# A change to a kernel

A Trainium2 kernel in raw Bass. Each change is traced through the code before it is run; then its result is given, and at the end why.

## The inputs

From the reference program:

~~~python
D_MODEL = 1024
BATCH = 1
SEQ = 512
DEPTH = 1
HEAD_DIM = 64
RWKV_HEADS = 16
RWKV_DIM = RWKV_HEADS * HEAD_DIM
DECAY_LORA = 64
AAA_LORA = 64
GATE_LORA = 160
GN_EPS = HEAD_DIM * 1e-5
RWKV_IN = 3 * RWKV_DIM + DECAY_LORA + AAA_LORA + GATE_LORA
DIL_GROUPS = ((128, 1), (512, 4), (2048, 16))
HEADS_PER_GROUP = 4
ATTN_HEADS = 3 * HEADS_PER_GROUP
ATTN_DIM = ATTN_HEADS * HEAD_DIM
ATTN_OUT_DIM = HEADS_PER_GROUP * HEAD_DIM
IN_SPLITS = (RWKV_DIM, RWKV_DIM, RWKV_DIM, DECAY_LORA, AAA_LORA, GATE_LORA,
             ATTN_DIM, ATTN_DIM, ATTN_DIM, D_MODEL, D_MODEL)
N_IN = RWKV_IN + 3 * ATTN_DIM + 2 * D_MODEL
MEM_LEN = 256
XATTN_HEADS = 4
XATTN_HEAD_DIM = D_MODEL // XATTN_HEADS
FFN_DIM = 4 * D_MODEL
NORM_EPS = 1e-6
DEPTH_2 = 2
F_WIDTH = D_MODEL
F_GROUP_DIM = 128
F_GROUPS = F_WIDTH // F_GROUP_DIM
RET_HEADS = 4
RET_DK = D_MODEL // RET_HEADS
RET_DV = D_MODEL // RET_HEADS
RET_QK = RET_HEADS * RET_DK
RET_V = RET_HEADS * RET_DV
CHUNK = 128
N_MOD = 6
def setup_inputs(seed=0):
    out = dict(first_inputs(seed))
    for name, value in second_inputs(seed + 1).items():
        if name != "x":
            out[name + "_2"] = value
    return out
def setup_inputs(seed=0):
    import zlib
    import numpy as np
    out = dict(_drawn_inputs(seed))
    spreads = {}
    factors = {'norm_mix_g': 3.945,
     'w2': 3.452,
     'a0': 4.133,
     'k_k': 5.35,
     'k_a': 3.173,
     'gn_w': 8.0,
     'gn_b': 8.0,
     'norm_x_g': 8.0,
     'norm_mem_g': 8.0,
     'norm_ffn_g': 3.089,
     'norm1_g_2': 7.319,
     'norm2_g_2': 6.045,
     'conv_b_2': 6.457,
     'final_g_2': 2.843}
    for name, (base, spread) in spreads.items():
        noise = np.random.default_rng([zlib.crc32(name.encode()), seed]).standard_normal(out[name].shape)
        drawn = base * np.exp(spread * noise) if base else spread * noise
        out[name] = __import__('jax').numpy.asarray(drawn.astype(out[name].dtype))
    for name, factor in factors.items():
        out[name] = (out[name] * factor).astype(out[name].dtype)
    return out
~~~

## The kernel

This version passes the check below. Parts that the changes do not touch are left out, as marked.

~~~python
import itertools
from contextlib import ExitStack
import numpy as np
import concourse.bass as bass
from concourse import mybir
P = 128
F32 = mybir.dt.float32
F32R = mybir.dt.float32r
ALU = mybir.AluOpType
ACT = mybir.ActivationFunctionType
AX_X = mybir.AxisListType.X
D = 1024
S = 512
M = 256
KT = D // P
TC = S // P
CH = 64
# ... lines 18 to 25 left out
AHEAD = 3
# ... lines 27 to 58 left out
        self.tiles, self.stages, self.source, self.conv, self.splits, self.gates = [], {}, [], [], {}, {}
# ... lines 60 to 114 left out
    def split(self, name, buf, n, free_after, but=0):
        self.splits[name] = (len(self.conv), len(self.conv) + n)
# ... lines 117 to 119 left out
        self.splits[name] = (len(self.conv), len(self.conv) + 2 * KT)
# ... lines 121 to 123 left out
def make_plan():
    p = Plan()
    p.split("n_mix", "A1", 8, None)
    for half in range(2):
        p.plain(f"qk{half}", "w_in_attn", 0, 768 * half, 6)
        p.token_major(f"v{half}", "w_in_attn", 0, 1536 + 384 * half, 384, TC)
# ... lines 130 to 156 left out
    before = "x_out"
# ... lines 158 to 161 left out
        before = f"down{c}"
    for l in range(LAYERS):
        p.split_halves(f"n1_{l}", "A1", "up3" if l == 0 else f"ff_in{l - 1}_2")
# ... lines 165 to 178 left out
        before = f"ret_out{l}"
# ... lines 180 to 186 left out
def build_program(nc, plan, ap, out):
    tiles, stages, conv, splits = plan.tiles, plan.stages, plan.conv, plan.splits
# ... lines 189 to 202 left out
    with ctx:
# ... lines 204 to 436 left out
            late = 1 if name == "Y" and p + 1 < PAIRS else 0
            eng.wait_ge(sem("rw_made"), STEP_NO[name, p] + 1 - early + late)
        def slot_of(name, p):
            return psum[:, 3:5, :] if STEP_NO[name, p] % 2 else psum[:, 5:7, :]
        def in_columns(name, p, w):
            return slot_of(name, p)[:, :, 0:4 * w].rearrange("p b (d s) -> p b d s", s=w)
        def by_token(x):
            return x.rearrange("p d h s -> p h d s")
        def by_head(x):
            return x.rearrange("p (d r) s -> p r d s", r=2)
        HALVES = slice(0, CH), slice(CH, P)
        def state(c):
            return SC_[:, c, :] if c > 1 else NP_[:, 0, :]
        def by_chunk(a):
            return a.rearrange("p (c t) -> p c t", t=CH)
        SIDE = [(n, 0) for n in ("zw", "za", "kb")]
        for p in range(PAIRS + 1):
            for n, q in (("bo", p), ("ty", p - 1), ("ks", p + 1), ("zg", p - 1), ("kb", p + 1)):
                if 0 <= q < PAIRS:
                    SIDE.append((n, q))
        SIDE_AT = {}
        for n, key in enumerate(SIDE):
            SIDE_AT[key] = n
        def side_free(eng, name, p):
            if SIDE_AT[name, p]:
                eng.wait_ge(sem("side_emptied"), SIDE_AT[name, p])
        def side_made(eng, name, p):
            eng.wait_ge(sem("side_made"), sum(1 for n, _ in SIDE[:SIDE_AT[name, p] + 1] if n != "kb"))
        def rsqrt(n):
            return stats[:, n % 2, :]
        def beside(p):
            if p + 2 < PAIRS:
                return list(range(*stages[f"rkv{p + 2}"]))
            t = stages["gate_a"][0] + 4 * (p + 2 - PAIRS)
            return list(range(t, t + 4))
        NORMS = ["mix", "mem", "x", "ffn", "final", "n2_0", "n1_1", "n2_1", "out"]
        CLOSED = {"final": f"down{len(chunks_of(FF1)) - 1}"}
        for l in range(LAYERS):
            CLOSED[f"n2_{l}"] = f"out{l}"
            CLOSED["out" if l == LAYERS - 1 else f"n1_{l + 1}"] = f"ff_out{l}_{len(chunks_of(FF2)) - 1}"
        FULL = KT - TAIL
        def squares_before(name):
            return sum(FULL + 2 * TAIL if n in CLOSED else KT for n in NORMS[:NORMS.index(name)])
        def half_square(name, j, h):
            return squares_before(name) + FULL + TAIL * h + j - FULL
        def half_tile(name, j):
            return TAIL * list(CLOSED).index(name) + j - FULL
        LATE_AT, STAT_AT, CAST_AT = (1, 3, 5), 7, (0, 2, KT - 1)
        def half_cols(h):
            return slice(W2 * h, W2 * (h + 1))
        def late_at(name):
            return (1, 3, 4) if name == "out" else LATE_AT
        def stat_at(name):
            return 6 if name == "out" else STAT_AT
        def split_source(q, cols):
            if conv[q][3] == slice(0, S):
                return tmp[:, q % 2, cols]
            return normalised_half(q)
        def normalised_half(q):
            return banks[5 + q % 2][:, 0:W2]
        def half_bank(h):
            return banks[7 if h else 4]
# ... lines 499 to 505 stand in the diff
        REQUESTS = [(None, TC)]
        REQUESTS += [(stages["rkv0"][1] - 1, 2 * TC, 3)]
        for p in range(PAIRS):
            last = stages[f"rkv{p + 1}"][1] - 1 if p + 1 < PAIRS else stages["gate_a"][0] + 3
            REQUESTS += [(last, 2 * TC)] * (p > 0) + [(last, 2 * TC, 3)] * (p + 1 < PAIRS)
        REQUESTS += [(stages["gate_a"][1] - 1, 2 * TC)]
        REQUESTS += [(stages["mix_out"][0] + 4, M // P), (stages["mem_k"][0] + 4, TC), (stages["up0"][0] + 2, TC, 2)]
        REQUESTS += half_requests("final")
        for l in range(LAYERS):
            if l:
                REQUESTS += half_requests(f"n1_{l}")
            for hd in range(XH):
                before = f"ret_k{l}_{hd + 1}" if hd + 1 < XH else f"ret_g{l}_{hd}"
                REQUESTS += [(stages[before][1] - 1, TC, AHEAD + (hd + 1 == XH))]
            REQUESTS += half_requests(f"n2_{l}")
        REQUESTS += half_requests("out")
        POOL_FROM = 5
        LAST_INVERSE = tmp[:, 0, half_cols(0)]
        X_PARTS = [(0, 1), (1, 2), (2, 4), (4, 6), (6, 8)]
        @block.sync
        def _(sp):
            first_up = min(u for u, _, _ in tiles[stages["up0"][0]]["blocks"])
            for u in range(n_units):
                n = u - first_up - 3 - ADA_LATE
                for i in (ada_units(n) if 0 <= n < ADA_SPAN else ()):
                    if i == 0:
                        sp.wait_ge(sem("x_done"), 1)
                    if i >= 4:
                        sp.wait_ge(sem("ada_used"), i - 3)
                    sp.dma_start(ADA_W[:, i % 4, :], ap["ada"][i]).then_inc(sem(f"ada_landed{i % 4}"), 16)
                if u == 2:
                    sp.wait_ge(sem(f"ld_x{len(X_PARTS) - 1}"), 16)
                if u == 3:
                    sp.dma_start(table[:, 256:TTOTAL], ap["table"][:, 256:TTOTAL]).then_inc(sem("ld_masks"), 16)
                    sp.dma_start(DIST, ap["dist"]).then_inc(sem("ld_dist"), 16)
                k = u % RAWS
                if u >= RAWS:
                    low_made(sp, u - RAWS)
                if u == 0:
                    sp.dma_start(params[:, 0:KT], ap["params"][:, 0:KT]).then_inc(sem("ld_gain"), 16)
                sp.dma_start(w_raw[:, k, :], ap["weights"][u]).then_inc(sem(f"w_landed{k}"), 16)
                for i in ((2,), (3, 4))[u] if u < 2 else ():
                    a, b = X_PARTS[i]
                    sp.dma_start(H[:, a:b, :], ap["x"][:, a:b, :]).then_inc(sem(f"ld_x{i}"), 16)
                if u == 2:
                    sp.dma_start(table[:, 0:256], ap["table"][:, 0:256]).then_inc(sem("ld_table"), 16)
                    sp.dma_start(params[:, KT:PTOTAL], ap["params"][:, KT:PTOTAL]).then_inc(sem("ld_params"), 16)
            pieces = [(0, 0, 4), (0, 4, 8), (1, 0, 2), (1, 2, 4), (1, 4, POOL_FROM)]
            for h, j0, j1 in pieces:
                sp.wait_ge(sem("y_done"), KT * h + j1)
                sp.dma_start(out[:, j0:j1, half_cols(h)], H[:, j0:j1, half_cols(h)]).then_inc(sem("stored"), 16)
            sp.wait_ge(sem("stored"), 16 * len(pieces))
            sp.wait_ge(sem("stored_last"), 16 * 2)
        @block.gpsimd
        def _(pool):
            done = [0]
            def low_weights(end):
                for u in range(done[0], min(end, n_units)):
                    if u in BY_VECTOR:
                        continue
                    k = u % RING
                    pool.wait_ge(sem("w_high" if u else "first_high"), u + 1)
# ... lines 568 to 583 left out
            for r, (t, cols, *ahead) in enumerate(REQUESTS):
                ahead = ahead[0] if ahead else AHEAD
                low_weights(max(u for u, _, _ in tiles[t]["blocks"]) + 1 + ahead if t is not None else AHEAD)
# ... lines 587 to 597 left out
        def _(pe):
            seen = {"low": 0, "weights": 0}
            def tile(t, first_conv, n=S, only=None, half=None, norm=None, scaled=True, inside=None):
                T = tiles[t]
                if T["previous"] is not None and not only and half != 1:
                    evacuated(pe, T["previous"])
                if norm and half == 1 and not only:
                    pe.wait_ge(sem("half_taken"), half_tile(norm, t - stages[CLOSED[norm]][0]) + 1)
                cols = slice(0, n) if half is None else half_cols(half)
                late = KT if conv[first_conv][3] == half_cols(0) and half != 0 else 0
                src = acts[T["src"]] if scaled else acts["A2"]
                dst = banks[bank_of(t)]
                for i, (u, col, k) in enumerate(T["blocks"]):
                    if only is not None and i != only:
# ... lines 612 to 614 left out
                    elif u + 1 > seen["weights"]:
# ... lines 616 to 620 left out
                    elif made > seen["low"]:
# ... lines 622 to 642 left out
                    if last_block[u] == (t, i) and not last and half != 0:
                        mm.then_inc(sem("unit_used"), 1)
                if last and half != 0:
                    mm.then_inc(sem("tile_done"), 1)
                elif last and norm:
# ... lines 648 to 666 left out
                pe.wait_ge(sem("sq_used"), s)
                pe.wait_ge(sem("stats_ready"), requests[0])
                chunks, o = range(TC // 2 * h, TC // 2 * (h + 1)), half_bank(h)
                for c in chunks:
                    nc.tensor.matmul(o[:, c:c + 1], square_sum[:, c * P:(c + 1) * P], ones[:, 0:1],
                                     start=(c == chunks[0]), stop=False, skip_group_check=True)
                pe.wait_ge(sem("sq_ready"), s + 1)
                for c in chunks:
                    mm = nc.tensor.matmul(o[:, c:c + 1], squares[:, s % 2, c * P:(c + 1) * P], ones[:, 0:1],
                                          start=False, stop=True, skip_group_check=True)
                mm.then_inc(sem("sq_used"), 1)
            def sum_first_half(name):
                pe.wait_ge(sem("sq_used"), half_square(name, KT - 1, 0) + 1)
                pe.wait_ge(sem("stats_ready"), requests[0])
                for c in range(TC // 2):
                    mm = nc.tensor.matmul(half_bank(0)[:, c:c + 1], square_sum[:, c * P:(c + 1) * P], ones[:, 0:1],
                                          start=(c == 0), stop=True, skip_group_check=True)
                if name == "final":
                    pe.wait_ge(sem("scaled_sq_used"), FULL + TAIL)
                    for c in range(TC // 2):
                        mm = nc.tensor.matmul(half_bank(0)[:, TC + c:TC + c + 1], scaled_square_sum[:, c * P:(c + 1) * P],
                                              ones[:, 0:1], start=(c == 0), stop=True, skip_group_check=True)
                mm.then_inc(sem("first_half_summed"), 1)
            def sum_second_half(norm):
                sum_half(norm, 1)
                if norm == "final":
                    s = FULL + 2 * TAIL - 1
                    chunks = range(TC // 2, TC)
                    pe.wait_ge(sem("scaled_sq_used"), s)
                    for c in chunks:
                        nc.tensor.matmul(half_bank(1)[:, TC + c:TC + c + 1], scaled_square_sum[:, c * P:(c + 1) * P],
                                         ones[:, 0:1], start=(c == chunks[0]), stop=False, skip_group_check=True)
                    pe.wait_ge(sem("scaled_sq_ready"), s + 1)
                    for c in chunks:
                        mm = nc.tensor.matmul(half_bank(1)[:, TC + c:TC + c + 1], scaled_squares[:, s % 2, c * P:(c + 1) * P],
                                              ones[:, 0:1], start=False, stop=True, skip_group_check=True)
                    mm.then_inc(sem("scaled_sq_used"), 1)
            def spread_half(norm, h):
                if norm == "final":
                    pe.wait_ge(sem("both_inverses"), h + 1)
                spread(half_bank(h), W2, first=TC // 2 if norm == "final" else 0)
            def closing(name, split, norm, first=0, behind=lambda t: None):
                t0, t1 = stages[name]
                for t in range(t0 + first, t1 - TAIL):
                    tile(t, splits[split][0])
                    behind(t)
                for t in range(t1 - TAIL, t1):
                    tile(t, splits[split][0], half=0, norm=norm)
                tile(t1 - 4, splits[split][0], half=1, norm=norm)
                sum_first_half(norm)
                n = len(tiles[t1 - 3]["blocks"])
                for i in range(n):
                    if i == n - 2:
                        spread_half(norm, 0)
                    tile(t1 - 3, splits[split][0], only=i, half=1, norm=norm)
                for t in (t1 - 2, t1 - 1):
                    tile(t, splits[split][0], half=1, norm=norm)
            def opening_halves(name, split, norm):
                t0 = stages[name][0]
                for h in range(2):
                    for k in range(KT):
                        for t in range(t0, t0 + 3):
# ... lines 729 to 736 stand in the diff
                    for t in range(t0, t0 + 3):
                        tile(t, splits[split][0], only=k)
                    if k == 4:
                        pe.wait_ge(sem("sq_used"), squares_before("ffn") + KT)
                        pe.wait_ge(sem("stats_ready"), requests[0])
                        for c in range(TC):
                            mm = nc.tensor.matmul(banks[5][:, c:c + 1], square_sum[:, c * P:(c + 1) * P], ones[:, 0:1],
                                                  start=(c == 0), stop=True, skip_group_check=True)
                        mm.then_inc(sem("ffn_summed"), 1)
                    if k == 6:
                        spread(banks[4])
            def spread_residual():
                r = requests[0] - 2
                for c in range(TC):
                    mm = nc.tensor.transpose(banks[6][:, c * P:(c + 1) * P],
                                             rsqrt(r + c // 2)[:, c % 2:c % 2 + 1].to_broadcast([P, P]), ident)
                mm.then_inc(sem("residual_spread"), 1)
            def spread(bank, n=S, first=0):
                requests[0] += 1
                r = requests[0] - 1
                pe.wait_ge(sem("inverse_ready"), r + 1)
                for c in range(n // P):
                    mm = nc.tensor.transpose(bank[:, c * P:(c + 1) * P],
                                             rsqrt(r)[:, first + c:first + c + 1].to_broadcast([P, P]), ident)
                mm.then_inc(sem("spread"), 1)
            def together(ts, split):
                for k in range(len(tiles[ts[0]]["blocks"]) if ts else 0):
                    for t in ts:
                        tile(t, splits[split][0], only=k)
            def opening(name, split, count):
                together(range(stages[name][0], stages[name][0] + count), split)
            def stage(name, split, n=S, norm=None, opened=0):
                opening(name, split, opened)
                for t in range(stages[name][0] + opened, stages[name][1]):
                    tile(t, splits[split][0], n)
                if norm:
                    sum_last(norm)
                    spread(banks[4])
            def gate_tile(name, split, j, blocks=range(KT)):
                for k in blocks:
                    tile(plan.gates[name][0][j], splits[split][0], only=k)
            def gated_stage(name, one, other, done=0):
                for t in range(stages[name][0] + done, stages[name][1]):
                    tile(t, splits[one if t in plan.gates[name][0] else other][0])
            pe.wait_ge(sem("warm_ready"), 1)
            for _ in range(3):
                nc.tensor.matmul(banks[7][:], tmp[:, 0, 0:P], tmp[:, 0, :], start=True, stop=True)
            q0, n_mix = stages["qk0"][0], splits["n_mix"][0]
            def unscaled(t, blocks):
                for k in blocks:
                    tile(t, n_mix, only=k, scaled=False)
            unscaled(q0, range(0, 4))
            unscaled(q0 + 1, range(0, 2))
            unscaled(q0, range(4, 6))
            unscaled(q0 + 1, range(2, 4))
            unscaled(q0, range(6, 7))
            unscaled(q0 + 1, range(4, 6))
            unscaled(q0, range(7, KT))
            unscaled(q0 + 1, range(6, KT))
            unscaled(q0 + 2, range(0, 5))
            pe.wait_ge(sem("ld_table"), 16)
            sum_last("mix")
# ... lines 799 to 803 left out
            for ts, blocks in (((v0, v0 + 1), range(2)), ((v0 + 2, v0 + 3), range(2)), (range(*stages["v0"]), range(2, KT))):
                for k in blocks:
                    for t in ts:
                        tile(t, n_mix, only=k)
            def slot(it, part):
                for n in slot_pieces(it, part):
                    tile((NOW[0] + NOW[1])[n // KT], splits["n_mix"][0], only=n % KT)
# ... lines 811 to 852 left out
            def next_blocks(i, blocks):
                for k in blocks:
                    tile(stages["rkv1"][0] + i, splits["n_mix"][0], only=k)
# ... lines 856 to 944 left out
            def side(name, p):
# ... lines 946 to 952 left out
                elif name == "za":
                    mm = nc.tensor.matmul(b[:], LW_DA[64:128, :], LORA[64:128, :], start=True, stop=True)
                elif name == "zg":
# ... lines 956 to 960 left out
                elif name == "ks":
                    mm = key_sums(b, p)
                elif name == "kb":
# ... lines 964 to 970 left out
                elif name == "bo":
# ... lines 972 to 994 left out
            def pieces_until(end, inside=None):
                while piece[0] < min(end, KT * len(filler)):
                    tile(filler[piece[0] // KT], n_mix, only=piece[0] % KT, inside=inside)
# ... lines 998 to 1146 left out
            for i, t in enumerate(range(*stages["mix_out"])):
                for k in range(KT):
                    if i == 4 and k == 4:
                        sum_last("mem", M)
                    tile(t, splits["merged"][0], only=k)
# ... lines 1152 to 1164 left out
            def x_out_blocks(j, blocks):
                for k in blocks:
                    tile(x_out + j, splits["x_o"][0], only=k)
            def x_query_blocks(j, blocks):
                for k in blocks:
                    tile(stages["x_q"][0] + j, splits["n_x"][0], only=k)
            opening("x_q", "n_x", 2)
            x_query_blocks(2, range(3))
            for hd in range(XH):
# ... lines 1174 to 1188 left out
                elif hd + 1 < XH:
# ... lines 1190 to 1222 left out
            for c, _ in enumerate(chunks_of(FF1)):
                for name, split in ((f"up{c}", "n_ffn"), (f"down{c}", f"hidden{c}")):
                    t0, t1 = stages[name]
                    def conditioning(t):
                        i = t - stages["up0"][0] - 2 - ADA_LATE
                        for u in (ada_units(i) if 0 <= i < ADA_SPAN else ()):
                            if u % ADA_CHUNKS == ADA_CHUNKS - 1:
                                modulation(u // ADA_CHUNKS)
                    opened = 0
                    if name == "up0":
                        opened = 3
                        opening_unscaled(name, split)
                    elif name == f"down{c}":
                        opened = 2
                        opening(name, split, 2)
                    for t in range(t0, t0 + opened):
                        conditioning(t)
                    if name == CLOSED["final"]:
                        closing(name, split, "final", opened, conditioning)
                    else:
                        for t in range(t0 + opened, t1):
                            tile(t, splits[split][0])
                            conditioning(t)
            for l in range(LAYERS):
                t0 = stages[f"fourier_in{l}"][0]
                def fourier_group(j):
                    g = KT * l + j
                    if j == 0:
                        pe.wait_ge(sem("fourier_tables"), 16 * (l + 1))
                    pe.wait_ge(sem("f_folded"), g + 1)
                    if g >= 2:
                        pe.wait_ge(sem("f_features"), g - 1)
                    for c in range(TC):
                        mm = nc.tensor.matmul(banks[4 + j % 2][:, c * P:(c + 1) * P],
                                              FOLDED[:, j % 2, c * P:(c + 1) * P], CS_FEAT, start=True, stop=True)
                    mm.then_inc(sem("f_feat"), 1)
                def cosines(o, features):
                    for r in range(2):
                        nc.tensor.matmul(o[:, 2 * r:HALF_WAVES:4], features(2 * r), QUARTER_COS[r], start=True, stop=True)
                    for c in range(2):
                        mm = nc.tensor.matmul(o[:, 1:HALF_WAVES:2], features(4 + 2 * c), ODD_COS[c], start=(c == 0),
                                              stop=(c == 1))
                    return mm
                def fourier_tokens(p):
                    n = KT // 2 * l + p
                    pe.wait_ge(sem("f_features"), 2 * n + 2)
                    if n == 0:
                        pe.wait_ge(sem("residual_copied"), 1)
                    if n >= 2:
                        pe.wait_ge(sem("f_unfolded"), n - 1)
                    b = banks[6 + p % 2]
                    cosines(b, lambda i: PF[:, i, p, :])
                    o = b[:, HALF_WAVES - 1:512]
                    for r in range(2):
                        nc.tensor.matmul(o[:, 4 - 2 * r:256:4], PF[:, 2 * r + 1, p, :], QUARTER_SIN[r], start=True, stop=True)
                    for c in range(2):
                        mm = nc.tensor.matmul(o[:, 1:256:2], PF[:, 5 + 2 * c, p, :], ODD_SIN[c], start=(c == 0),
                                              stop=(c == 1))
                    mm.then_inc(sem("f_made"), 1)
                def fourier_nyquist():
                    pe.wait_ge(sem("f_features"), KT * (l + 1))
                    columns = PF.rearrange("p i q (g f) -> p i (q g) f", f=CH)
                    cosines(banks[4][0:KT, :], lambda i: columns[:, i + 1, :, 0]).then_inc(sem("f_nyquist"), 1)
                opening_halves(f"fourier_in{l}", f"n1_{l}", f"n1_{l}" if l else "final")
# ... lines 1287 to 1300 stand in the diff
                fourier_group(KT - 2)
                gate_tile(f"fourier_out{l}", f"n1_{l}", 0, range(KT // 2 + 1))
                fourier_tokens(2)
                fourier_group(KT - 1)
                gate_tile(f"fourier_out{l}", f"n1_{l}", 0, range(KT // 2 + 1, KT))
                fourier_tokens(3)
                fourier_nyquist()
                gate_tile(f"fourier_out{l}", f"n1_{l}", 1)
                gated_stage(f"fourier_out{l}", f"n1_{l}", f"fourier{l}", 2)
                def head_tiles(hd, what):
                    for t in range(*stages[f"ret_{what}{l}_{hd}"]):
                        tile(t, splits[f"n1_{l}"][0])
                head_tiles(0, "q")
                head_tiles(0, "k")
                head_tiles(0, "v")
                for hd in range(XH):
                    n = XH * l + hd
                    head_tiles(hd, "g")
                    pe.wait_ge(sem("ret_low"), 5 * n + 2 + hd % 2)
                    for c in range(TC):
                        if TC * n + c >= 2:
                            pe.wait_ge(sem("ret_masked"), TC * n + c - 1)
                        for k in range(2):
                            o, cols = banks[4 + c % 2][:], slice(c * P, (c + 1) * P)
                            nc.tensor.matmul(o, RK_HI[:, k, cols], RQ_HI[:, k, :], start=(k == 0), stop=False)
                            nc.tensor.matmul(o, RK_HI[:, k, cols], RQ_LO[:, k, :], start=False, stop=False)
                            mm = nc.tensor.matmul(o, RK_LO[:, k, cols], RQ_HI[:, k, :], start=False, stop=(k == 1))
                        mm.then_inc(sem("ret_raw"), 1)
                    if hd + 1 < XH:
                        head_tiles(hd + 1, "q")
                    else:
                        gate_tile(f"ret_out{l}", f"n1_{l}", 0)
                    pe.wait_ge(sem("ret_low"), 5 * n + 5)
                    if hd:
                        pe.wait_ge(sem("tmp_ready"), splits[f"ret{l}"][0] + 2 * hd)
                    for d in range(2):
                        for c in range(TC):
                            o, cols, high = banks[6 + d][:], slice(P * d, P * (d + 1)), RP_HI[:, c // 2, c % 2, :]
                            nc.tensor.matmul(o, RV_HI[:, c, cols], high, start=(c == 0), stop=False)
                            nc.tensor.matmul(o, RV_HI[:, c, cols], RP_LO[:, c, :], start=False, stop=False)
                            mm = nc.tensor.matmul(o, RV_LO[:, c, cols], high, start=False, stop=(c == TC - 1))
                        mm.then_inc(sem("ret_y"), 1)
                    if hd + 1 < XH:
                        tile(stages[f"ret_k{l}_{hd + 1}"][0], splits[f"n1_{l}"][0])
                    else:
                        gate_tile(f"ret_out{l}", f"n1_{l}", 1, range(0, KT // 2))
                    pe.wait_ge(sem("ret_sq_sum"), n + 1)
                    for c in range(TC):
                        mm = nc.tensor.matmul(banks[5][:, c:c + 1], ROT[:, 2, c * P:(c + 1) * P], ones[:, 0:1], start=True,
                                              stop=True)
                    mm.then_inc(sem("ret_var"), 1)
                    if hd + 1 < XH:
                        tile(stages[f"ret_k{l}_{hd + 1}"][0] + 1, splits[f"n1_{l}"][0])
                    else:
                        gate_tile(f"ret_out{l}", f"n1_{l}", 1, range(KT // 2, KT))
                    pe.wait_ge(sem("ret_copied"), 2 * n + 2)
                    spread(banks[6])
                    if hd + 1 < XH and hd % 2:
                        head_tiles(hd + 1, "v")
                gated_stage(f"ret_out{l}", f"n1_{l}", f"ret{l}", 2)
                closing(f"out{l}", f"m{l}", f"n2_{l}")
                opening_halves(f"ff_in{l}_0", f"n2_{l}", f"n2_{l}")
                for c, _ in enumerate(chunks_of(FF2)):
# ... lines 1364 to 1369 left out
                    else:
                        closing(f"ff_out{l}_{c}", f"ff{l}_{c}", "out" if l == LAYERS - 1 else f"n1_{l + 1}", 2)
            sum_second_half("out")
            spread_half("out", 1)
# ... lines 1374 to 1378 left out
        def _(act):
            ahead = [0]
# ... lines 1381 to 1393 left out
            def cast_to(last):
                while ahead[0] <= last:
                    u, k = ahead[0], ahead[0] % RING
# ... lines 1397 to 1400 left out
                    ahead[0] += 1
# ... lines 1402 to 1422 left out
            def take_together(ts, take, ahead):
                us = sorted({u for t in ts for u, _, _ in tiles[t]["blocks"]})
                cast_to(us[-1] + ahead)
# ... lines 1426 to 1443 left out
            def square_half(name, j, h):
# ... lines 1445 to 1452 left out
                if name == "final":
                    scaled_square(j, s - squares_before(name), half_cols(h))
            def closing(name, following=None):
                t0 = stages[CLOSED[name]][0]
                for j in range(FULL):
# ... lines 1458 to 1460 left out
                    if name == "final":
                        scaled_square(j, j, slice(0, S))
                follow(t0 + FULL)
                for j in range(FULL, KT):
                    square_half(name, j, 0)
                    cast_to(tiles[t0 + KT - 1]["blocks"][-1][0])
                    if following:
                        cast_opening(following, spare_slots(name))
# ... lines 1469 to 1471 left out
            def high_halves(split, norm, following, shifts=None):
                for i, q in enumerate(range(*splits[split])):
                    for j in range(FULL + 1, KT):
                        if i == LATE_AT[j - FULL - 1]:
                            square_half(norm, j, 1)
# ... lines 1477 to 1486 left out
            for j in range(KT):
# ... lines 1488 to 1491 left out
                if j == 1:
                    act.wait_ge(sem("w_landed0"), 16)
                    nc.scalar.copy(w_hi[:, 0, UNIT // 2:UNIT], w_raw[:, 0, UNIT // 2:UNIT]).then_inc(sem("w_high"), 1)
                    ahead[0] = 1
# ... lines 1496 to 1507 left out
            def take_operand(t):
                half = int(t >= stages["qk1"][0])
                j, T = t - stages[f"qk{half}"][0], tiles[t]
                if T["rows"]:
                    take_tile(t, VT[:, T["token"], 384 * half:384 * half + 384], 384)
                else:
                    take_tile(t, QK[:, 6 * half + j, :], scale=0.125 if j < 3 else 1.0)
# ... lines 1515 to 1793 left out
            for c, _ in enumerate(chunks_of(FF1)):
# ... lines 1795 to 1804 left out
                if CLOSED["final"] == f"down{c}":
                    closing("final", "fourier_in0")
# ... lines 1807 to 1809 left out
            for l in range(LAYERS):
                act.dma_start(DFT, ap["dft"]).then_inc(sem("fourier_tables"), 16)
                high_halves(f"n1_{l}", f"n1_{l}" if l else "final", f"fourier_in{l}", shifts_of(l, 0))
# ... lines 1813 to 1928 left out
                for c, (a, n) in enumerate(chunks_of(FF2)):
                    t0 = stages[f"ff_in{l}_{c}"][0]
                    q = splits[f"ff{l}_{c}"][0]
                    for j in range(n):
                        i = FF2 * l + a + j
                        for half in range(2):
                            if 2 * i + half >= 2:
                                act.wait_ge(sem("conv_done"), 2 * i + half - 1)
                            take_tile(t0 + 2 * j + half, FRAW[:, half, 8:8 + S])
# ... lines 1938 to 1946 left out
                    elif l < LAYERS - 1:
                        closing(f"n1_{l + 1}", f"fourier_in{l + 1}")
# ... lines 1949 to 1963 left out
        def _(dve):
# ... lines 1965 to 2024 left out
            def add_half_squares(name, j, h):
# ... lines 2026 to 2029 left out
                if name == "final":
# ... lines 2031 to 2044 left out
                do(V_.tensor_scalar(two, two, EPS, None, ALU.add), "stats_ready")
            def half_statistic(name, h):
                if h:
                    dve.wait_ge(sem("sq_used"), half_square(name, KT - 1, h) + 1)
                else:
                    dve.wait_ge(sem("first_half_summed"), list(CLOSED).index(name) + 1)
                if name == "final":
                    final_statistic(h)
                    return
                statistic(half_bank(h)[:, TC // 2 * h:TC // 2 * (h + 1)], D, TC // 2, EPS)
            def spread_of(name):
                if name == "final":
                    r = counts["stats_ready"] - 1
                    dve.wait_ge(sem("inverse_ready"), r + 1)
                    one, two = rsqrt(r)[:, 0:TC // 2], rsqrt(r)[:, TC // 2:TC]
                    do(V_.tensor_tensor(two, two, one, ALU.mult), "both_inverses")
                spread_out()
            def add_half(name, j, h, scale):
                t = stages[CLOSED[name]][0] + j
                x, y = H[:, j, half_cols(h)], banks[bank_of(t)][:, half_cols(h)]
                if h:
                    tile_done(dve, t)
                else:
                    dve.wait_ge(sem("half_done"), half_tile(name, j) + 1)
                ins = (V_.tensor_tensor(x, x, y, ALU.add) if scale is None else
                       V_.scalar_tensor_tensor(x, y, scale, x, ALU.mult, ALU.add))
                do(ins, *((f"bank_free{bank_of(t)}", tiles[t]["use"]) if h else ("half_taken", half_tile(name, j) + 1)))
            def closing(name, scale, behind=lambda j: None):
                t0 = stages[CLOSED[name]][0]
                for j in range(FULL + 1):
                    if j:
                        add_squares(name, j - 1)
                        if name == "final":
                            add_scaled(j - 1, slice(0, S))
                    if j < FULL:
                        add_to_h(t0 + j, j, scale(j))
                    else:
                        add_half(name, FULL, 0, scale(FULL))
                    behind(j)
                for j in range(FULL + 1, KT):
                    add_half(name, j, 0, scale(j))
                    add_half_squares(name, j - 1, 0)
                    behind(j)
                add_half_squares(name, KT - 1, 0)
                half_statistic(name, 0)
                add_half(name, FULL, 1, scale(FULL))
                spread_of(name)
            def last_half(name, i, scale):
                for j in range(FULL + 1, KT):
                    if i == late_at(name)[j - FULL - 1]:
                        add_half_squares(name, j - 1, 1)
                        add_half(name, j, 1, scale(j))
                if i == stat_at(name):
                    half_statistic(name, 1)
                if i == KT:
                    spread_of(name)
            def half_inverse(h):
                return half_bank(h)[:, 0:W2]
            def split_halves(split, name, scale, gain, shifts=None):
                q0, q1 = splits[split]
                at = [0]
                def lows(end):
                    for i in range(at[0], end):
                        low(q0 + i, None if shifts is None else shifts[:, i % KT:i % KT + 1])
                    at[0] = max(at[0], end)
                for i in range(2 * KT):
                    last_half(name, i, scale)
                    if i in LATE_AT:
                        lows(i)
                    h, j = divmod(i, KT)
                    do(V_.scalar_tensor_tensor(normalised_half(q0 + i), H[:, j, half_cols(h)], gain(j),
                                               half_inverse(h), ALU.mult, ALU.mult), "tmp_ready")
                    lows(i)
                lows(2 * KT)
            def inverse_deviation(name, n=S, beside=lambda: None):
                dve.wait_ge(sem("sq_used"), squares_before(name) + KT)
                statistic(banks[5][:, 0:n // P], D, n // P, EPS)
                beside()
                spread_out()
            def scaled_by(dst, src, g, signal, n=S):
                do(V_.scalar_tensor_tensor(dst, src, g, banks[4][:, 0:n], ALU.mult, ALU.mult), signal)
            def add_to_h(t, j, scale=None):
                if scale is None:
                    take_tile(t, lambda b: V_.tensor_tensor(H[:, j, :], H[:, j, :], b[:], ALU.add))
                else:
                    take_tile(t, lambda b: V_.scalar_tensor_tensor(H[:, j, :], b[:], scale, H[:, j, :], ALU.mult,
                                                                   ALU.add))
            do(V_.memset(tmp[:, 0, :], 0.0), "warm_ready")
            dve.wait_ge(sem("w_landed0"), 16)
            do(V_.tensor_copy(w_hi[:, 0, 0:UNIT // 2], w_raw[:, 0, 0:UNIT // 2]), "first_high")
            dve.wait_ge(sem("ld_gain"), 16)
            for j in range(KT):
                dve.wait_ge(sem("x_high"), j + 1)
                do(V_.scalar_tensor_tensor(acts["A2"][:, 1, j, :], H[:, j, :], prm("g_mix", j),
                                           acts["A2"][:, 0, j, :].bitcast(F32), ALU.mult, ALU.subtract), "x_low")
            for j in range(KT - 1):
                add_squares("mix", j)
            inverse_deviation("mix")
            def normalised(j, d):
                scaled_by(d, H[:, j, :], prm("g_mix", j), "tmp_ready")
                if j == 1:
                    do(V_.tensor_copy(square_sum[:], banks[4][:]))
                if j in (1, 2, 3, 5):
                    query_or_key(0.125 if j < 4 else 1.0)
            taken = [0]
            def query_or_key(scale):
                i = taken[0]
                taken[0] += 1
                take_tile(stages["qk0"][0] + i, lambda b: V_.scalar_tensor_tensor(
                    QK[:, i, :], b[:], scale, square_sum[:], ALU.mult, ALU.mult))
            split_all("n_mix", normalised)
            query_or_key(1.0)
            query_or_key(1.0)
            dve.wait_ge(sem("ld_params"), 16)
            do(V_.memset(RAW, 0.0))
            do(V_.tensor_scalar(half_k_a, prm("k_a", 0, KT), 0.5, None, ALU.mult))
            do(V_.tensor_scalar(rest_k_a, half_k_a, -1.0, 1.0, ALU.mult, ALU.add))
            do(V_.tensor_scalar(half_bias, prm("w0", 0, 16), 0.5, None, ALU.mult), "rw_zeroed")
            do(V_.memset(MCX, 0.0))
            def difference(t, i):
                evacuated(dve, t)
                raw = RAW[:, i % 2, :]
                do(V_.tensor_tensor(DIFF, raw[:, 7:7 + S], raw[:, 8:8 + S], ALU.subtract))
            def mixed(i, mu, dst):
                do(V_.scalar_tensor_tensor(dst, DIFF, prm("mu", mu), RAW[:, i % 2, 8:8 + S], ALU.mult, ALU.add), "shift_done")
            def shift(t, i, mu, dst):
                difference(t, i)
                mixed(i, mu, dst)
            def pair_difference(p, i):
                difference(stages[f"rkv{p}"][0] + i, 3 + 3 * p + i)
            def pair_mixed(p, i):
                mixed(3 + 3 * p + i, 8 * i + p, (R, K, V)[i])
# ... lines 2177 to 2180 left out
            def shift_slot(it):
                for t in slot_tiles(it, 0) + slot_tiles(it, 1) + slot_tiles(it, 2):
# ... lines 2183 to 2185 left out
                    elif i >= 3:
# ... lines 2187 to 2518 left out
            def beside_norm(j):
# ... lines 2520 to 2522 left out
                elif j == 5:
# ... lines 2524 to 2593 left out
            for c, _ in enumerate(chunks_of(FF1)):
# ... lines 2595 to 2601 left out
                def behind(j):
                    modulate(16 * c + 8 + j)
                    l = 16 * c + 8 + j - (ADA_SPAN + ADA_LATE + 2)
                    if 0 <= l < LAYERS:
# ... lines 2606 to 2608 left out
                        for i in range(2):
                            do(V_.scalar_tensor_tensor(scaled[:, 16 * l + 8 * i:16 * l + 8 * i + 8],
                                                       mods[:, ADA * l + 24 * i + 8:ADA * l + 24 * i + 16], 1.0,
                                                       prm(f"norm{i + 1}_{l}", 0, 8), ALU.add, ALU.mult))
                    if l == LAYERS:
                        do(V_.tensor_tensor(both_gains, scaled[:, 0:KT], prm("g_final", 0, KT), ALU.mult))
                if CLOSED["final"] == f"down{c}":
                    closing("final", lambda j: None, behind)
# ... lines 2617 to 2620 left out
            for l in range(LAYERS):
# ... lines 2622 to 2625 left out
                if l:
                    split_halves(f"n1_{l}", f"n1_{l}", lambda j: mods[:, ADA * (l - 1) + 40 + j:ADA * (l - 1) + 41 + j],
                                 gain(0), shifts_of(l, 0))
                else:
                    split_halves("n1_0", "final", lambda j: None, lambda j: both_gains[:, j:j + 1], shifts_of(0, 0))
# ... lines 2631 to 2734 left out
                for c, (a, n_hidden) in enumerate(chunks_of(FF2)):
                    t0 = stages[f"ff_in{l}_{c}"][0]
                    def gated(j, d):
                        i = FF2 * l + a + j
                        for half in range(2):
                            evacuated(dve, t0 + 2 * j + half)
                            raw, o, col = FRAW[:, half, :], CONV[:, i % 2, half, :], FF2 * half + a + j
# ... lines 2742 to 2749 left out
                    if c == len(chunks_of(FF2)) - 1:
                        closing("out" if l == LAYERS - 1 else f"n1_{l + 1}", lambda j: mod(5, j))
# ... lines 2752 to 2761 left out
def constant_arrays():
# ... lines 2763 to 2794 left out
    quarter, half = np.arange(CH), np.arange(P)
    dft = [sequence_waves(i, 4 * np.arange(CH + 1))[0], sequence_waves(i, 4 * quarter[1:])[1]]
    dft += sequence_waves(i, 4 * quarter + 2)
    for c in range(2):
        dft += sequence_waves(i + P * c, 2 * half + 1)
# ... lines 2800 to 2817 left out
def lay_out(inputs, plan):
# ... lines 2819 to 2825 left out
    group = [np.arange(P) + P * (2 * g + half) for half in range(2) for g in range(3)]
# ... lines 2827 to 2834 left out
    for u, src in enumerate(plan.source):
# ... lines 2836 to 2841 left out
        elif src[0] == "rows":
# ... lines 2843 to 2882 left out
~~~

## The check

Each version is built for the chip and then run in the instruction-level simulator with its race detector on. The run must end, and the outputs must be finite and agree with the reference within bounds. A version can fail by a data race, a semaphore race, a deadlock, NaN or inf, wrong values, a read of memory that it has not written, or a refusal by the build. The simulator fills memory that was never written with NaN and refuses most reads of bytes that still belong to an earlier tile.

## Change 1, to the kernel above

~~~diff
--- before.py
+++ after.py
@@ -499,7 +499,7 @@
         def half_requests(name):
             t = stages[CLOSED[name]][1] - 1
             n = TC if name == "final" else TC // 2
-            return [(t, n, spare_slots(name)), (t, n, 3)] if name != "out" else [(t, n, 0)] * 2
+            return [(t, n, spare_slots(name)), (t, n, 4 if name == "final" else 3)] if name != "out" else [(t, n, 0)] * 2
         def spare_slots(name):
             t0, t1 = stages[CLOSED[name]][0] + FULL, stages[CLOSED[name]][1] - 1
             return RING - 1 - tiles[t1]["blocks"][-1][0] + tiles[t0]["blocks"][0][0]
@@ -729,8 +729,13 @@
                             tile(t, splits[split][0], only=k, half=h)
                         if h == 0 and k == 3:
                             sum_second_half(norm)
-                        if h == 0 and k == (5 if norm == "final" else 4):
+                        if h == 0 and k == 4 and norm != "final":
                             spread_half(norm, 1)
+                    if norm == "final":
+                        for k in range(KT):
+                            if h == 0 and k == 2:
+                                spread_half(norm, 1)
+                            tile(t0 + 3, splits[split][0], only=k, half=h)
             def opening_unscaled(name, split):
                 t0 = stages[name][0]
                 for k in range(KT):
@@ -1287,14 +1292,15 @@
                 if l == 0:
                     spread_residual()
                 for j in range(2, KT):
-                    if j == 2:
-                        for k in range(KT // 2):
-                            tile(t0 + 3, splits[f"n1_{l}"][0], only=k)
-                    elif j == 3:
-                        for k in range(KT // 2, KT):
-                            tile(t0 + 3, splits[f"n1_{l}"][0], only=k)
+                    ahead = 1 if l == 0 else 0
+                    if j in (2, 3):
+                        for k in range(KT // 2 * (j - 2), KT // 2 * (j - 1)):
+                            tile(t0 + 3 + ahead, splits[f"n1_{l}"][0], only=k)
+                    elif ahead and j >= KT - 2:
+                        for k in range(KT // 2 * (j - KT + 2), KT // 2 * (j - KT + 3)):
+                            tile(t0 + KT - 1, splits[f"n1_{l}"][0], only=k)
                     else:
-                        tile(t0 + j, splits[f"n1_{l}"][0])
+                        tile(t0 + j + ahead, splits[f"n1_{l}"][0])
                     fourier_group(j - 2)
                     if j >= 4 and j % 2 == 0:
                         fourier_tokens((j - 4) // 2)
~~~

### Trace

1. The diff, hunk by hunk.
   - `half_requests`: the second request of "final" takes 4 units ahead instead of 3. This alters Pool's `low_weights` bound.
   - `opening_halves`, first part: for "final", `spread_half(norm, 1)` leaves the three-tile `k` loop, where it stood after `k == 5`. The other norms keep `k == 4`.
   - `opening_halves`, second part: for "final", tile `t0 + 3` runs its eight blocks in each half after the three-tile loop. The spread sits before its block 2 in half 0.
   - The Fourier loop at layer 0: tiles shift by one through `ahead`, and the last tile is split over `j` = 6 and 7.

2. Does the Fourier loop still issue every tile once? At l = 0, j = 2 and 3 issue `t0 + 4`, blocks 0..3 then 4..7; j = 4 issues `t0 + 5`; j = 5 issues `t0 + 6`; j = 6 and 7 issue `t0 + 7`, blocks 0..3 then 4..7. With `t0 .. t0 + 3` from the opening, all eight are covered. At l = 1, `ahead` is 0, j = 2, 3 issue `t0 + 3` and j = 4..7 issue `t0 + j`, as before. `fourier_group(j - 2)` keeps its own waits on `f_folded` and `f_features`. Coverage is complete.

3. Does the new tile take its bank while the closing stage still holds it? With `only=0, half=0`, the test `T["previous"] is not None and not only and half != 1` holds, since `not 0` is true. So block 0 calls `evacuated(pe, T["previous"])`. If the previous user is the last down tile, its second half is taken by `add_half(name, 7, 1, ...)` at DVE trip i = 5, because `LATE_AT` is (1, 3, 5). That comes before any statistic of the second half, and the wait guards the reuse.

4. The request of 4: the second request asks Pool for `max u + 1 + 4` low weights before it goes on to the inverse. If a tile is one unit, that reaches unit `t0 + 3`, which matches the tile moved forward. Whether ACT can cast that fourth unit in time depends on `RING`, `cast_opening` and the rest of the body of `high_halves`, all left out. This stays unsettled and carries no weight.

5. The moved spread: what must PE finish before it issues it? In half 0, PE now runs k = 0..7 for `t0, t0 + 1, t0 + 2`, then blocks 0 and 1 of `t0 + 3`, then `spread_half(norm, 1)`. Before the diff it ran only k = 0..5. PE works its program in order, and a wait in front of a matmul holds what follows.

   Each block k of the split product needs both the high and low activation parts. `late = KT if conv[first_conv][3] == half_cols(0) and half != 0 else 0` gives 0 for half 0, so block k uses the k-th conversion of the split, q0 + k. The wait is the branch `elif made > seen["low"]`, whose neighbouring lines are left out. Its form shows that PE tracks how far low parts have been made. So block 7 of half 0 needs low q0 + 7.

6. When does DVE make low q0 + 7? `split_halves` is printed whole. Each trip runs `last_half(name, i, scale)`, then `lows(i)` if i is 1, 3 or 5, then the normalise, then `lows(i)` again. `lows(end)` covers `range(at[0], end)`, so the end is excluded.
   - i = 0: normalise 0, `lows(0)` makes none.
   - i = 1: the early `lows(1)` makes low 0; normalise 1.
   - i = 5: `add_half(.., 7, 1)`, low 4, normalise 5.
   - i = 6: normalise 6, then low 5.
   - i = 7: `half_statistic("final", 1)` (since `stat_at` is 7), normalise 7, then `lows(7)` makes low 6. Low 7 is not yet made.
   - i = 8: `last_half` comes first, and `if i == KT: spread_of(name)` fires, before normalise 8 and `lows(8)`, the call that would make low 7.

7. What does `spread_of` wait for? For "final" it waits `inverse_ready`, multiplies the two inverses with signal "both_inverses", and calls `spread_out()`. The body of `spread_out` is left out. Directly after it, normalise 8 has h = 1 and reads `half_inverse(1)`, that is `half_bank(1)[:, 0:W2]`, the bank PE fills in `spread_half(norm, 1)`. `spread` ends with `mm.then_inc(sem("spread"), 1)`, and `inverse_deviation` likewise calls `spread_out()` before its users read bank 4. So `spread_out` is where DVE waits for PE's spread.

8. Do the two waits close a cycle? PE at block k = 7 of `t0`, half 0, waits for low 7. DVE makes low 7 only after `spread_of` at i = 8. That waits for PE's `spread` increment, which PE now issues after block 7 of all three tiles and two blocks of `t0 + 3`. The `sum_second_half` at k = 3 is no trouble: it needs the squares following i = 5, and DVE's i = 7 statistic gets its `sq_used` from it. The old spread after k = 5 needed low 5 only, made at i = 6; even k = 6 would have been met by low 6 at i = 7. Block 7 cannot be met.

   Can another engine supply low 7? The printed `lows` runs in the DVE program, and Pool's `low_weights` handles weights. ACT supplies the high parts. No printed line gives PE another route.

9. Could the non-final norms also be caught? They keep the spread at k = 4, needing low 4, made by i = 5. Those calls are safe. The first layer's call `opening_halves(..., "final")` is the only one hit, and it is always reached.

10. Weighing: the Fourier reshuffle covers its tiles, and the bank reuse is guarded by `evacuated`. The fourth weight unit is undecided. The spread placement is met on every schedule: PE waits for low 7 while DVE waits for the spread that PE would issue later. The forecast is a deadlock at the opening of `fourier_in0`, resting on `spread_out` holding DVE for the spread, as its callers require.

Verdict before the run: it deadlocks (chance of passing: 5 in 100).

### Result

The version deadlocked.

~~~text
DeadlockException: Deadlock detected!
simulate(): machine quiescent with 24 timeline(s) still parked — deadlock:
  Core 0: PE waits for DVE, DVE waits for PE.
  Core 0: PE is stuck at I-13594 (Matmult, kernel.py:638): low_done (Sem140) is 97 and must be >= 98. DVE I-2
~~~

## Trying a fix

Step 8 found it: PE's block 7 needs the 98th `low_done`; DVE, at 97, has yet to make low 7. The message is cut at "DVE I-2". Making low 7 before `spread_of` breaks the cycle and keeps the moved spread; returning the spread to `k == 5` would not.

~~~diff
--- before.py
+++ after.py
@@ -2115,4 +2115,6 @@
                     at[0] = max(at[0], end)
                 for i in range(2 * KT):
+                    if i == KT and name == "final":
+                        lows(i)
                     last_half(name, i, scale)
                     if i in LATE_AT:
~~~

At i = 8, `lows(8)` makes low 7 from the already normalised half before DVE waits for the spread, so PE can finish block 7 and reach it. Counts and order of `low_done` stay the same. DVE waiting directly for PE suggests the inverse, and so the request of 4, was already served. The remaining risk is ACT's left-out casting and the shifted Fourier tiles, which the deadlock may have hidden. Chance of passing: 84 in 100.

The patched version passed the check.

The run confirms that making low 7 before `spread_of` ends the deadlock, and that the request of 4 and the shifted Fourier tiles pass with it; the patched version was not run on a chip. The patch cures the fault: the moved spread and the early `t0 + 3` both stay. It gives up only DVE's chance to go on to `spread_of` before low 7, and adds no wait of PE's. The try rests partly on left-out lines: the bodies of `low` and `spread_out`, ACT's casting, and the split's start index, so that the 98th `low_done` is low 7 is inferred and borne out by the run that passed.

## Why change 1 failed

The rule comes from the code's waits: a low part that PE needs before it issues the spread must be made by DVE before DVE waits for that spread. `lows(i)` excludes its end, so trip 7 leaves low 7 for trip 8, behind `spread_of`. The old place after `k == 5` needed only low 5, from trip 6, and that protected the same DVE lines.

A chip would hang too, since each engine's in-order stream would park on a semaphore nobody raises (not run).

The trace in hindsight. The forecast was right, by the right cause. Step 6 decided it, and step 8 joined it to PE's block 7.

Step 7 inferred the wait inside the left-out `spread_out`; "DVE waits for PE" supports it. Step 5 inferred the low-part wait from a partly printed branch; the `low_done` line confirms it. Step 4's doubt about the request of 4 is settled for the simulator, because the patched version keeps that request and adds only a call of `lows(i)` at `i == KT` for "final".

To carry over. When a PE instruction that another engine waits for is moved later past operand-consuming blocks, list every operand those blocks need and check that none of them is made only after the waiting engine's wait, minding exclusive loop ends.
